# A change to a kernel

A Trainium2 kernel in raw Bass. Each change is traced through the code before it is run; then its result is given, and at the end why.

## The inputs

From the reference program:

~~~python
D_MODEL = 1024
BATCH = 1
SEQ = 1024
DEPTH = 2
N_MIXERS = 2
EPS = 1e-6
A_HEADS = 8
A_HEAD_DIM = D_MODEL // A_HEADS
A_KEY_DIM = A_HEADS * A_HEAD_DIM
A_VAL_DIM = A_HEADS * A_HEAD_DIM
A_QKV_DIM = 2 * A_KEY_DIM + A_VAL_DIM
A_IN_DIM = A_QKV_DIM + A_VAL_DIM + 2 * A_HEADS
CONV_WIDTH = 4
CHUNK = 64
B_HEADS = 8
B_HEAD_DIM = D_MODEL // B_HEADS
B_WIDTH = B_HEADS * B_HEAD_DIM
B_IN_DIM = 4 * B_WIDTH
Q_BLOCK = 128
N_A_LAYERS = (DEPTH + 1) // 2
N_B_LAYERS = DEPTH // 2
kernel_name = 'hybrid_gated_deltanet_stick_breaking'
_drawn_inputs = setup_inputs
def setup_inputs(seed: int = 0) -> dict:
    key = jax.random.key(seed)
    ks = jax.random.split(key, 14)
    f32 = jnp.float32
    x = jax.random.normal(ks[0], (BATCH, SEQ, D_MODEL), f32)
    norm_w = 1.0 + 0.02 * jax.random.normal(ks[1], (DEPTH, D_MODEL), f32)
    a_w_in = jax.random.normal(ks[2], (N_A_LAYERS, D_MODEL, A_IN_DIM), f32) * D_MODEL ** -0.5
    a_conv_w = jax.random.normal(ks[3], (N_A_LAYERS, CONV_WIDTH, A_QKV_DIM), f32) * CONV_WIDTH ** -0.5
    a_a_log = jnp.log(jax.random.uniform(ks[4], (N_A_LAYERS, A_HEADS), f32, 1.0, 16.0))
    dt = jnp.exp(jax.random.uniform(ks[5], (N_A_LAYERS, A_HEADS), f32, np.log(1e-3), np.log(1e-1)))
    a_dt_bias = dt + jnp.log(-jnp.expm1(-dt))
    a_o_norm = 1.0 + 0.02 * jax.random.normal(ks[6], (N_A_LAYERS, A_HEAD_DIM), f32)
    a_w_out = jax.random.normal(ks[7], (N_A_LAYERS, A_VAL_DIM, D_MODEL), f32) * A_VAL_DIM ** -0.5
    b_w_in = jax.random.normal(ks[8], (N_B_LAYERS, D_MODEL, B_IN_DIM), f32) * D_MODEL ** -0.5
    b_w_out = jax.random.normal(ks[9], (N_B_LAYERS, B_WIDTH, D_MODEL), f32) * B_WIDTH ** -0.5
    final_norm_w = 1.0 + 0.02 * jax.random.normal(ks[10], (D_MODEL,), f32)
    return {'x': x, 'norm_w': norm_w, 'a_w_in': a_w_in, 'a_conv_w': a_conv_w, 'a_a_log': a_a_log,
            'a_dt_bias': a_dt_bias, 'a_o_norm': a_o_norm, 'a_w_out': a_w_out,
            'b_w_in': b_w_in, 'b_w_out': b_w_out, 'final_norm_w': final_norm_w}
def setup_inputs(seed=0):
    import zlib
    import numpy as np
    out = dict(_drawn_inputs(seed))
    spreads = {}
    factors = {}
    for name, (base, spread) in spreads.items():
        noise = np.random.default_rng([zlib.crc32(name.encode()), seed]).standard_normal(out[name].shape)
        drawn = base * np.exp(spread * noise) if base else spread * noise
        out[name] = __import__('jax').numpy.asarray(drawn.astype(out[name].dtype))
    for name, factor in factors.items():
        out[name] = (out[name] * factor).astype(out[name].dtype)
    return out
~~~

## The kernel

This version passes the check below. Parts that the changes do not touch are left out, as marked.

~~~python
from contextlib import ExitStack
from math import log
import concourse.bass as bass
from concourse import mybir
ALU = mybir.AluOpType
ACT = mybir.ActivationFunctionType
F32 = mybir.dt.float32
F32R = mybir.dt.float32r
P = 128
D = 1024
T = 1024
KB = D // P
NC = T // P
H = 8
HALF = 512
# ... lines 16 to 42 left out
class Signal:
    def __init__(self, handle, per, credit=0):
        self.handle, self.per, self.credit = handle, per, credit
    def wait(self, eng, rnd, n):
        eng.wait_ge(self.handle, (rnd + self.credit) * self.per + n)
def build(nc, x, norm_w, a_w_in, a_conv_w, a_a_log, a_dt_bias, a_o_norm, a_w_out,
          b_w_in, b_w_out, final_norm_w, out):
    V, A, G, PE = nc.vector, nc.scalar, nc.gpsimd, nc.tensor
# ... lines 51 to 59 left out
    with ExitStack() as ctx:
        def sb(name, shape, dt=F32, stack=ctx):
            return stack.enter_context(nc.sbuf_tensor(name, shape, dt))
        def sem(name):
            return ctx.enter_context(nc.semaphore(name))
        psum = ctx.enter_context(nc.psum_tensor("psum", [P, 8, HALF], F32))
        u_hi = sb("u_hi", [P, KB, T], F32R)
# ... lines 67 to 69 left out
        u_lo = sb("u_lo", [P, KB, T], F32R)
# ... lines 71 to 80 left out
        ident = sb("ident", [P, P])
        ones = sb("ones", [P, P])
        eps_d = sb("eps_d", [P, 1])
        q_scale = sb("q_scale", [P, 1])
        cols = sb("cols", [P, P])
        rsb = sb("rsb", [P, T])
        rs_tok = sb("rs_tok", [P, NC])
        NORM_COL, ONORM_COL = 96, 120
        late_mem = ExitStack()
        late = sb("late", [P, KB - HOME, T], stack=late_mem)
        def xT(cb):
            return home[:, cb, :] if cb < HOME else late[:, cb - HOME, :]
        square_mem = ExitStack()
        sq = sb("sq", [P, 2, T], stack=square_mem)
        acc = sb("acc", [P, T], stack=square_mem)
# ... lines 96 to 101 left out
        x_stage = sb("x_stage", [P, NC, D], stack=norm_mem)
# ... lines 103 to 124 left out
        o_nrm = sd("o_nrm", [P, HALF])
        o_sq = sd("o_sq", [P, HALF])
# ... lines 127 to 135 left out
        after = sb("after", [P, P], F32R, delta_mem)
# ... lines 137 to 166 left out
        t_hi = sb("t_hi", [P, 3, KB // 2, HALF], F32R, attn_mem)
        t_mem = ExitStack()
        t_raw = sb("t_raw", [P, 3, KB // 2, HALF], stack=t_mem)
        t_mem.close()
        t_lo = sb("t_lo", [P, 3, KB // 2, HALF], F32R, attn_mem)
# ... lines 172 to 174 left out
        b12 = o_row[:, :, :].rearrange("p a (c t) -> p (a c) t", t=HALF)
        attn_mem.close()
        def sig(name, per, credit=0):
            return Signal(sem(name), per, credit)
# ... lines 179 to 184 left out
        u_hi_done, u_lo_done = sem("u_hi_done"), sem("u_lo_done")
        res_out, late_in = sem("res_out"), sem("late_in")
        o_out, o_back = [sem(f"o_out{i}") for i in range(2)], [sem(f"o_back{i}") for i in range(H - 1)]
        oe_hi, oe_lo, ol_hi, ol_lo = sem("oe_hi"), sem("oe_lo"), sem("ol_hi"), sem("ol_lo")
        out_done = [sem(f"out_done{i}") for i in range(4)]
        consts, consts_d, consts_a = sem("consts"), sem("consts_d"), sem("consts_a")
# ... lines 191 to 197 stand in the diff
        logit_done = sem("logit_done")
        masks_done, graw_hi = sem("masks_done"), sem("graw_hi")
        gate_pe, gate_dve, gate_act = sem("gate_pe"), sem("gate_dve"), sem("gate_act")
        fin_ready, fin_sum, fin_ln, fin_rs, fin_done = (sem(f"fin_{n}") for n in ("ready", "sum", "ln", "rs", "done"))
# ... lines 202 to 279 left out
        NUMBER = {key: n for n, key in enumerate(SEQ)}
# ... lines 281 to 300 left out
        def split_hi(key):
# ... lines 302 to 307 left out
            A.activation(tiles(w_hi, key), tiles(w_raw, key), ACT.Copy).then_inc(hi_done, 1)
        def split_lo(key):
            G.wait_ge(hi_done, NUMBER[key] + 1)
            G.tensor_tensor(tiles(w_lo, key), tiles(w_raw, key), tiles(w_hi, key).bitcast(F32),
                            ALU.subtract).then_inc(lo_done, 1)
# ... lines 313 to 316 left out
        def products(key, first, last):
            n, by_k, ks = NUMBER[key], key in BY_K, heads_of(key)
            for m in range(first, last):
# ... lines 320 to 329 left out
                if key in U_ROUND and half == 0 and part == 0:
                    PE.wait_ge(u_lo_done, KB * U_ROUND[key] + k + 1)
                if key == ("early", 0) and half == 0 and part == 0:
                    PE.wait_ge(oe_lo, k + 1)
                mm = PE.matmul(psum[:, half], (w_hi, w_hi, w_lo)[part][:, n % 2, k],
                               (u_hi, u_lo, u_hi)[part][:, k, half * HALF:(half + 1) * HALF],
# ... lines 336 to 340 left out
        def last_group(i):
# ... lines 342 to 346 left out
            for k in range(2):
                for part in range(3):
                    mm = PE.matmul(psum[:, i % 2], tiles((w_hi, w_hi, w_lo)[part], key)[:, k, c],
                                   (u_hi, u_lo, u_hi)[part][:, EARLY + k, half * HALF:(half + 1) * HALF],
# ... lines 351 to 357 left out
        def place(p, name):
            return first_of(p) + ORDER.index(name)
# ... lines 360 to 367 left out
        def late_square(cb):
            return sq[:, cb % 2, half_range(cb // 2 % 2)]
# ... lines 370 to 376 left out
        def right(u, t, name, j):
# ... lines 378 to 380 left out
            return u[:, k, half * HALF:(half + 1) * HALF]
        def factor_hi(f):
# ... lines 383 to 385 left out
            else:
                p, name = (f - 4) // 7 + 1, ORDER[(f - 4) % 7]
                if name in ("p5", "p6", "p7", "p3"):
                    A.wait_ge(s_made, 4 * p - 3 + ("p5", "p6", "p7", "p3").index(name))
                A.wait_ge(pair_in[p % 2], 32 * (p // 2 + 1))
                A.wait_ge(pair_ready, 3 if f < 6 else 4 if f < 8 else f - RING + 1)
            A.activation(ring(w_hi, f), left(f), ACT.Copy).then_inc(s_hi, 1)
# ... lines 393 to 415 left out
        def plain_products(first, last):
            for m in range(first, last):
# ... lines 418 to 425 left out
                if part == 0:
                    PE.wait_ge(ub_lo_dve, LO_DVE.index((name, k % HALF_KB)) + 1)
                mm = PE.matmul(psum[:, g % 2], ring((w_hi, w_hi, w_lo)[part], 2 * (g % 2) + k // HALF_KB)[:, k % HALF_KB],
                               right(*((u_hi, t_hi), (u_lo, t_lo), (u_hi, t_hi))[part], name, k % HALF_KB),
# ... lines 430 to 432 left out
        def pair_products(p, first, last):
            for m in range(first, last):
# ... lines 435 to 446 left out
                if p == 1 and part == 0:
                    if (name, j) in LO_DVE:
                        PE.wait_ge(ub_lo_dve, LO_DVE.index((name, j)) + 1)
                    else:
                        PE.wait_ge(ub_lo_pool, LO_POOL.index((name, j)) + 1)
                mm = PE.matmul(pair_bank(p, name), ring((w_hi, w_hi, w_lo)[part], f)[:, j],
                               right(*((u_hi, t_hi), (u_lo, t_lo), (u_hi, t_hi))[part], name, j),
# ... lines 454 to 457 left out
        def tail_products(key, g, cols, ks):
            n = NUMBER[key]
            for k in ks:
                for part in range(3):
                    mm = PE.matmul(psum[:, (g - FIRST["out", 0]) % 2, 0:cols.stop - cols.start],
                                   (w_hi, w_hi, w_lo)[part][:, n % 2, k], (u_hi, u_lo, u_hi)[part][:, k, cols],
                                   start=k == 0 and part == 0, stop=k == KB - 1 and part == 2)
            return mm
        def tail_group(key):
            PE.wait_ge(lo_done, NUMBER[key] + 1)
            PE.wait_ge(proj_taken, FIRST["out", 0] + key[1] - 1 if key in TAIL[2:4] else FIRST[key] - 1)
            tail_products(key, FIRST[key], half_range(int(key[0] == "again")), range(KB)).then_inc(proj_ready, 1)
        SECOND_BANKS = (3, 5)
        SECOND_AT = ((0, 2), (2, 4), (4, 5), (5, 6), (6, 7))
        def second_block(half, first, last):
            if first == 0:
                PE.wait_ge(lo_done, NUMBER["out", 1] + 1)
            for k in range(first, last):
                for part in range(3):
                    mm = PE.matmul(psum[:, SECOND_BANKS[half]], (w_hi, w_hi, w_lo)[part][:, NUMBER["out", 1] % 2, k],
                                   (u_hi, u_lo, u_hi)[part][:, k, half_range(half)],
# ... lines 479 to 481 left out
        QUARTERS = [slice(HALF + i * 2 * P, HALF + (i + 1) * 2 * P) for i in range(2)]
        FIN_BEHIND = {TAIL[9 + n]: n for n in range(4)}
        def in_all(fill):
            return [sum(fill[:s + 1]) for s in range(len(fill))]
# ... lines 486 to 490 left out
        FILLS[H - 1] = (ENDING, sum(FILL_6), [sum(FILL_6) + n for n in in_all(FILL_7)])
        assert FILLS[H - 1][2][-1] == sum(6 * heads_of(key) for key in ENDING)
# ... lines 493 to 503 left out
        def ended(t, s):
            blocks, first, last = fill_range(t, s)
            ends = []
            for key in blocks:
                size = 6 * heads_of(key)
                for half, end in enumerate((size - 3 if key in BY_K else size // 2, size)):
# ... lines 510 to 525 left out
        def half_range(half):
            return slice(half * HALF, (half + 1) * HALF)
        STEP_AT = [sum(sum(STEP_FILL, ())[:n]) for n in range(2 * NC + 1)]
# ... lines 529 to 538 left out
            return min(4, Q_BLOCKS[s] + 1 - 4 * g)
        def half_of(tensor, half):
            return tensor[:, 4 * half:4 * half + 4, :]
        def bank(n, blocks=4):
# ... lines 543 to 548 stand in the diff
        GATE_RAW = 5
        @block.sync
        def _(sp):
            sp.wait_ge(consts_d, 1)
            sp.dma_start(rows[0:NORM_COL, :], a_conv_w[0].rearrange("w (b c) -> (w b) c", c=P)
                         ).then_inc(par_in, 16)
            sp.dma_start(rows[NORM_COL:NORM_COL + 2 * KB, :], norm_w.rearrange("l (b c) -> (l b) c", c=P)
                         ).then_inc(par_in, 16)
            sp.dma_start(rows[ONORM_COL:ONORM_COL + 1, :], a_o_norm).then_inc(par_in, 16)
            for cb in range(KB):
                c = slice(cb * P, (cb + 1) * P)
                sp.dma_start(x_stage[:, :, c], x_v[:, :, c]).then_inc(x_in[cb], 16)
                if cb == 0:
                    load_w(sp, "gate", wa_v[:, :, 4 * D - 112:4 * D + 16])
            def of_a(key):
# ... lines 564 to 571 stand in the diff
            sp.wait_ge(res_out, 16 * (KB - HOME))
            arrive(sp)
            all_arrived(sp, 1)
            sp.dma_start(row_a[:, 0, :], a_a_log.broadcast_to((P, H))).then_inc(row_in, 16)
# ... lines 576 to 578 left out
            def store_o(t, half):
                og_done.wait(sp, t, half + 1)
                sp.dma_start(o_rows[t, :, half_range(half)], o_nrm[:, :]).then_inc(o_out[half], 16)
# ... lines 582 to 605 left out
            for k in range(HOME, KB):
                sp.dma_start(xT(k), resid[0, k]).then_inc(late_in, 16)
            for cb in range(HOME + 1, KB):
                load_next(("early", cb))
            for i in range(2):
                load_w(sp, ("last", i), wao_v[:, EARLY:H, i * HALF:(i + 1) * HALF])
            def load_pair(p):
# ... lines 613 to 619 left out
                for i, col in enumerate(((0, D), (3 * D, 2 * D))[p % 2]):
                    sp.dma_start(raw_of(p)[:, i], wb_v[:, :, col + h * P:col + (h + 1) * P]).then_inc(pair_in[p % 2], 16)
            def store_b(h, part_no):
                half = 1 - part_no
                bo_done.wait(sp, h, part_no + 1)
                sp.dma_start(b_rows[h][:, half_range(half)], o_row[:, h % 2, half_range(half)]).then_inc(o_out[h % 2], 16)
            load_pair(0)
            load_pair(1)
            for k in range(KB):
                sp.wait_ge(proj_taken, LAST_GROUP + KB + k + 1)
                sp.dma_start(resid[1, k], xT(k)).then_inc(res_out, 16)
# ... lines 631 to 648 left out
            for k in (0, 1):
                sp.dma_start(xT(k), resid[1, k]).then_inc(x_in[k], 16)
            all_arrived(sp, 2)
            for k in range(2, KB):
                sp.dma_start(xT(k), resid[1, k]).then_inc(x_in[k], 16)
# ... lines 654 to 664 left out
        def _(pool):
# ... lines 666 to 669 left out
            G.memset(ident[:, :], 0.0).then_inc(consts, 1)
            select(ident[:, :], 0, 1, [[-1, P]], ALU.not_equal, 1.0, 1)
            def add_squares(rnd, cb):
                sq_done.wait(pool, rnd, cb + 1)
                if cb >= 2:
                    acc_done.wait(pool, rnd, cb - 1)
                G.tensor_tensor(acc[:, :], acc[:, :], sq[:, cb % 2], ALU.add).then_inc(acc_done.handle, 1)
# ... lines 677 to 696 left out
                return n
            strict = level[:, 0, :].rearrange("p (a c) -> p a c", c=SMALL)
            select(strict, -1, 1, [[-SMALL, BLOCKS], [-1, SMALL]], ALU.is_ge, 0.0, n)
            select(strict, 0, 1, [[-SMALL, BLOCKS], [0, SMALL]], ALU.is_ge, 0.0, n + 1)
# ... lines 701 to 710 stand in the diff
            n = levels(1, LEVELS, n + 1)
            G.memset(own_block[:, :], 1.0).then_inc(consts, 1)
            blocks_of(own_block[:, :], SMALL, False, n + 1)
            n += 3
# ... lines 715 to 718 left out
            G.tensor_copy(ones_r[:, :], ones[:, :]).then_inc(masks_done, 1)
# ... lines 720 to 741 left out
            def early_lo(k):
                pool.wait_ge(oe_hi, k + 1)
                G.tensor_tensor(u_lo[:, k, :], o_raw[:, k, :], u_hi[:, k, :].bitcast(F32),
                                ALU.subtract).then_inc(oe_lo, 1)
            def prepare(h, s):
# ... lines 747 to 751 left out
                for l, at in enumerate((5, 6, LEVEL_AT[1] + 1, LEVEL_AT[2] + 1)):
# ... lines 753 to 757 left out
            split_lo(("k", 0))
            split_lo(("v", 0))
# ... lines 760 to 762 left out
            split_lo(("q", 1))
            split_lo(("k", 1))
            for t in range(-1, H):
                for s in range(SLOTS):
# ... lines 767 to 771 left out
                    for key in blocks_ended(t, s):
                        if after_next(key)[0] != "out":
                            split_lo(after_next(key))
            def add_b_squares():
                for cb in range(1, KB):
# ... lines 777 to 779 left out
                    r = half_range(0)
                    G.tensor_tensor(acc[:, r], acc[:, r], sq[:, cb % 2, r], ALU.add).then_inc(b_acc, 1)
            def input_lo(name, first=0, last=HALF_KB):
                for j in range(first, last):
                    pool.wait_ge(ub_hi, HI_ORDER.index((name, j)) + 1)
                    src = b12[:, j] if name == "p4" else right(o_raw, t_raw, name, j)
                    G.tensor_tensor(right(u_lo, t_lo, name, j), src, right(u_hi, t_hi, name, j).bitcast(F32),
# ... lines 787 to 819 left out
            split_lo(("out", 0))
            scale_gate(H - 1)
            split_lo(("out", 1))
            arrive(pool)
            all_arrived(pool, 2)
            for key in TAIL[2:]:
                split_lo(key)
        @block.scalar
        def _(act):
# ... lines 829 to 835 stand in the diff
                if name in ("p1", "p2", "p3"):
                    cb = j if name == "p1" else HALF_KB + j
                    if cb >= EARLY:
                        act.wait_ge(proj_ready, LAST_GROUP + KB * (1 if name == "p2" else 2))
                    src = xT(cb)[:, half_range(1 if name == "p3" else 0)]
                    scale = cols[:, NORM_COL + KB + cb:NORM_COL + KB + cb + 1]
# ... lines 842 to 844 left out
                else:
                    act.wait_ge(t_made, T_ORDER.index((name, j)) + 1)
# ... lines 847 to 849 left out
                A.activation(dst, src, ACT.Copy, scale=scale).then_inc(ub_hi, 1)
            def scaled_b12(j):
                A.activation(b12[:, j], xT(j)[:, half_range(1)], ACT.Copy,
                             scale=cols[:, NORM_COL + KB + j:NORM_COL + KB + j + 1]).then_inc(b12_done, 1)
            def b_square(cb):
                r = half_range(0)
                if cb >= 3:
                    act.wait_ge(b_acc, cb - 2)
                A.activation(acc[:, r] if cb == 0 else sq[:, cb % 2, r], xT(cb)[:, r], ACT.Square).then_inc(b_sq, 1)
            def b_square_late(cb):
                if cb == 0:
                    act.wait_ge(b_acc, KB - 1)
# ... lines 862 to 870 stand in the diff
                A.activation(rsb[:, :], banks(2), ACT.Ln, bias=eps_d[:, 0:1], scale=1.0 / D).then_inc(nln_done, 1)
                act.wait_ge(nln_done, rnd + 1)
                A.activation(rsb[:, :], rsb[:, :], ACT.Exp, scale=-0.5).then_inc(nrs_done, 1)
            def output_upper(k):
                if k < H - 1:
                    act.wait_ge(o_back[k], 32 if k < EARLY else 16)
                A.activation(u_hi[:, k, :], o_raw[:, k, :], ACT.Copy).then_inc(u_hi_done, 1)
            def take(key, half, dst):
# ... lines 879 to 904 stand in the diff
            arrive(act)
            split_hi(("k", 0))
            all_arrived(act, 1)
            act.wait_ge(logit_done, 1)
            A.activation(gtmp[:, 0], logits[:, :, 0:H], ACT.Exp, scale=-1.0).then_inc(gate_act, 1)
# ... lines 910 to 914 left out
            A.activation(gtmp[:, 2], gtmp[:, 2], ACT.Exp, scale=-1.0).then_inc(gate_act, 1)
# ... lines 916 to 918 left out
            A.activation(g_parts[:, 0], graw[:, :, :], ACT.Copy).then_inc(graw_hi, 1)
# ... lines 920 to 925 left out
            def square_kq(h):
                for n, s in enumerate((1, 0)):
# ... lines 928 to 934 left out
                    A.activation(sq_kq[n], conv[:, s], ACT.Square).then_inc(sq_ready.handle, 1)
# ... lines 936 to 950 left out
            def norm_scale(t, half):
                osum_ready.wait(act, t, half + 1)
                A.activation(o_rs[:, :], psum[:, 5 if half == 0 else 2], ACT.Ln, bias=eps_d[:, 0:1], scale=1.0 / P
                             ).then_inc(oln_done.handle, 1)
                oln_done.wait(act, t, half + 1)
                A.activation(o_rs[:, :], o_rs[:, :], ACT.Exp, scale=-0.5).then_inc(ors_ready.handle, 1)
            def square_o(t, half):
# ... lines 958 to 962 left out
                A.activation(o_sq[:, :], psum[:, 3], ACT.Square).then_inc(osq_done.handle, 1)
            def late_hi(t, half):
                og_done.wait(act, t, half + 1)
                A.activation(u_hi[:, t, half_range(half)], o_raw[:, t, half_range(half)], ACT.Copy
                             ).then_inc(ol_hi, 1)
            def early_hi(k):
                act.wait_ge(o_back[k], 16)
                A.activation(u_hi[:, k, :], o_raw[:, k, :], ACT.Copy).then_inc(oe_hi, 1)
            def recur(t, s):
                n = s // 3
                if s % 3 == 1:
                    vn_ready.wait(act, t, n + 1)
                    A.activation(v_new[:, :], psum[:, 2, P:2 * P], ACT.Copy).then_inc(vn_done.handle, 1)
# ... lines 976 to 981 left out
            def prepare(h, s):
                c = h % 2
                if s == 0:
                    for n in range(2):
                        sums_ready.wait(act, h, n + 1)
                        A.activation(rs_kq[n], banks(4 + 2 * n), ACT.Ln, bias=eps_d[:, 0:1]
                                     ).then_inc(ln_done.handle, 1)
                if s == 1:
                    for n in range(2):
                        ln_done.wait(act, h, n + 1)
                        A.activation(rs_kq[n], rs_kq[n], ACT.Exp, scale=-0.5,
                                     bias=(0.0, q_scale[:, 0:1])[n]).then_inc(rs_ready.handle, 1)
                if s == 2:
                    for n, (dst, bk) in enumerate(((flat(decT[:, c]), 6), (eg, 4))):
                        args_ready.wait(act, h, n + 1)
                        A.activation(dst, banks(bk), ACT.Exp).then_inc(dec_ready.handle, 1)
                if s == 3:
                    norm_done.wait(act, h, 1)
                    args_ready.wait(act, h, 3)
                    A.activation(flat(dec), banks(4), ACT.Copy).then_inc(dec_ready.handle, 1)
                if s == LEVEL_AT[1] - 1:
                    qg_done.wait(act, h, 1)
                for l in range(1, LEVELS):
                    if s == LEVEL_AT[l] - 1:
                        for g in range(2):
                            inv_mm[g].wait(act, h, 3 * l - 2)
                            rows = changed_rows(l)
                            A.activation(inv[0:rows, g, :, 0:rows], rows_of(4 + 2 * g, l, P)[:, :, 0:rows], ACT.Copy
                                         ).then_inc(inv_ev[g].handle, 1)
                    if s == LEVEL_AT[l]:
                        for g in range(2):
                            inv_mm[g].wait(act, h, 3 * l - 1)
                            A.activation(Xs[0:changed_rows(l), g, :, 0:SIDE], rows_of(4 + 2 * g, l, SIDE), ACT.Copy
# ... lines 1015 to 1065 left out
            def take_plain(g):
                act.wait_ge(pair_ready, g + 1)
                A.activation(b_raw[:, g % 2, half_range(g // 2)], psum[:, g % 2], ACT.Copy).then_inc(pair_act, 1)
            def take_pair(p, name):
# ... lines 1070 to 1079 left out
                A.activation(dst[:, half_range(0)], pair_bank(p, name), ACT.Copy).then_inc(pair_act, 1)
# ... lines 1081 to 1114 left out
            def softplus(h, s, last_weights=False):
                w, slot, bk = (Q_BLOCKS[s] + 1) * P, s % 2, 2 + 2 * (s % 2)
                mask_done.wait(act, h, s + 1)
                A.activation(soft[:, slot, 0:w], banks(bk)[:, 0:w], ACT.Abs).then_inc(soft_a.handle, 1)
# ... lines 1119 to 1121 left out
                A.activation(soft[:, slot, 0:w], soft[:, slot, 0:w], ACT.Exp, scale=-1.0).then_inc(soft_b.handle, 1)
# ... lines 1123 to 1160 left out
            def inverse_rms_of_tokens(n):
# ... lines 1162 to 1164 left out
                A.activation(sq[:, 0], banks(FIN_BANKS[n]), ACT.Square,
                             accum_out=fin_s[:, n, 0:1]).then_inc(fin_sum, 1)
                act.wait_ge(fin_sum, n + 1)
                A.activation(fin_s[:, n, 1:2], fin_s[:, n, 0:1], ACT.Ln, bias=eps_d[:, 0:1], scale=1.0 / D
                             ).then_inc(fin_ln, 1)
                act.wait_ge(fin_ln, n + 1)
                A.activation(fin_s[:, n, 1:2], fin_s[:, n, 1:2], ACT.Exp, scale=-0.5).then_inc(fin_rs, 1)
            for j in range(2, len(TAIL)):
                split_hi(TAIL[j])
                if TAIL[j - 2] in FIN_BEHIND:
                    inverse_rms_of_tokens(FIN_BEHIND[TAIL[j - 2]])
            for n in range(3, NC):
# ... lines 1177 to 1186 stand in the diff
                dst, hi = right(u_lo, t_lo, name, j), right(u_hi, t_hi, name, j).bitcast(F32)
                dve.wait_ge(ub_hi, HI_ORDER.index((name, j)) + 1)
                if name in ("p6", "b12"):
                    V.tensor_tensor(dst, b12[:, j] if name == "b12" else right(o_raw, t_raw, name, j), hi, ALU.subtract).then_inc(ub_lo_dve, 1)
                else:
                    cb = j if name == "p1" else HALF_KB + j
                    col = NORM_COL + KB + cb
                    V.scalar_tensor_tensor(out=dst, in0=xT(cb)[:, half_range(1 if name == "p3" else 0)],
                                           scalar=cols[:, col:col + 1], in1=hi, op0=ALU.mult, op1=ALU.subtract
                                           ).then_inc(ub_lo_dve, 1)
            def difference_t1(j):
                dve.wait_ge(b12_done, j + 1)
                dve.wait_ge(col_done, 1)
                V.scalar_tensor_tensor(out=right(o_raw, t_raw, "p5", j), in0=xT(j)[:, half_range(0)],
                                       scalar=minus_col[:, j:j + 1], in1=b12[:, j], op0=ALU.mult, op1=ALU.add
                                       ).then_inc(t_made, 1)
            def sums_t(j):
                low_col, high_col = NORM_COL + KB + j, NORM_COL + KB + HALF_KB + j
# ... lines 1205 to 1208 left out
                V.scalar_tensor_tensor(out=t3, in0=xT(HALF_KB + j)[:, half_range(1)],
                                       scalar=cols[:, high_col:high_col + 1], in1=b12[:, j],
                                       op0=ALU.mult, op1=ALU.subtract).then_inc(t_made, 1)
                dve.wait_ge(t_made, n + 1)
                V.scalar_tensor_tensor(out=t2, in0=xT(j)[:, half_range(0)], scalar=cols[:, low_col:low_col + 1],
                                       in1=t3, op0=ALU.mult, op1=ALU.add).then_inc(t_made, 1)
                dve.wait_ge(t_made, n + 2)
                V.scalar_tensor_tensor(out=t4, in0=xT(HALF_KB + j)[:, half_range(0)],
                                       scalar=cols[:, high_col:high_col + 1], in1=t2,
                                       op0=ALU.mult, op1=ALU.subtract).then_inc(t_made, 1)
            def take_pair(p, name):
                first = 0 if p % 2 == 0 else 2
                one, two = b_raw[:, first], b_raw[:, first + 1]
                before, after_half = half_range(0), half_range(1)
# ... lines 1223 to 1232 left out
                else:
                    dve.wait_ge(pair_dve, 5 * p - 5 + BY_DVE.index(name))
# ... lines 1235 to 1240 left out
            def output_lower(k):
                dve.wait_ge(u_hi_done, KB + k + 1)
                V.tensor_tensor(u_lo[:, k, :], o_raw[:, k, :], u_hi[:, k, :].bitcast(F32),
                                ALU.subtract).then_inc(u_lo_done, 1)
            def rms_by_tokens(rnd):
                dve.wait_ge(rst_ready, rnd + 1)
                V.tensor_copy(rs_tok[:, :], psum[:, 5, 0:NC]).then_inc(rst_done, 1)
            V.memset(rows[:, :], 0.0).then_inc(consts_d, 1)
            V.memset(ones[:, :], 1.0).then_inc(consts_d, 1)
            V.memset(q_scale[:, :], -0.5 * log(P)).then_inc(consts_d, 1)
# ... lines 1251 to 1269 stand in the diff
                return t.rearrange("p n h -> p h n")
            rms_by_tokens(0)
            dve.wait_ge(rst_done, 1)
            dve.wait_ge(gate_pe, 1)
# ... lines 1274 to 1300 left out
            def conv_tap(h, tap_no):
                s, w = tap_no // 4, tap_no % 4
                col = (3 * w + s) * H + h
                tap, by = raw[:, s % 2, w:w + T], cols[:, col:col + 1]
# ... lines 1305 to 1317 left out
            def take_a(key, half):
# ... lines 1319 to 1334 left out
                V.tensor_tensor(raw[:, slot, 3 + half * HALF:3 + (half + 1) * HALF], psum[:, half],
                                rsb[:, half_range(half)], ALU.mult).then_inc(proj_taken, 1)
            def add_output(cb, group, first_late):
# ... lines 1338 to 1341 left out
                V.tensor_tensor(xT(cb)[:, half_range(half)], psum[:, group % 2], xT(cb)[:, half_range(half)], ALU.add
# ... lines 1343 to 1348 left out
            def late_lo(t, half, n):
                dve.wait_ge(ol_hi, n)
                V.tensor_tensor(u_lo[:, t, half_range(half)], o_raw[:, t, half_range(half)],
                                u_hi[:, t, half_range(half)].bitcast(F32), ALU.subtract
                                ).then_inc(ol_lo, 1)
            def copy_o(t, half):
# ... lines 1355 to 1359 left out
                V.tensor_scalar(o_nrm[:, :], psum[:, 3], cols[:, ONORM_COL:ONORM_COL + 1], None, ALU.mult
                                ).then_inc(o_copied.handle, 1)
            def norm_o(t, half):
# ... lines 1363 to 1368 left out
                if t >= EARLY:
                    dve.wait_ge(proj_ready, FIRST["z", H - 1] + 2)
                    dst = o_raw[:, t, half_range(half)]
                V.tensor_tensor(dst, o_nrm[:, :], z_s[:, half_range(half)], ALU.mult).then_inc(og_done.handle, 1)
# ... lines 1373 to 1407 left out
            def tokens(h, half):
                tok_ready.wait(dve, h, 2 * half + 1)
                for n, (dst, g) in enumerate(((k_tail, 2), (v_beta, 0))):
# ... lines 1411 to 1438 left out
            def prepare(h, s):
                c = h % 2
                if s == 2:
                    for n, (dst, part_no) in enumerate(((kT, 1), (qT, 0))):
# ... lines 1443 to 1475 left out
            V.tensor_reduce(own_col[:, :], ident[:, :].rearrange("p (b c) -> p c b", b=BLOCKS),
# ... lines 1477 to 1482 left out
            for part_no, part in enumerate("qkv"):
# ... lines 1484 to 1488 left out
            for t in range(-1, H):
                for s in range(SLOTS):
# ... lines 1491 to 1502 left out
                    for n, at in enumerate(LATE_AT):
# ... lines 1504 to 1512 left out
            V.tensor_scalar(minus_col[:, :], cols[:, NORM_COL + KB:NORM_COL + KB + HALF_KB], -1.0, None, ALU.mult
# ... lines 1514 to 1541 left out
            def mask(h, s):
                qb = Q_BLOCKS[s]
                diag = banks(2 + 2 * (s % 2))[:, qb * P:(qb + 1) * P]
                sc_ready.wait(dve, h, s + 1)
                V.tensor_tensor(diag, diag, causal[:, :], ALU.min).then_inc(mask_done.handle, 1)
            def softplus_sum(h, s):
                w, slot, bk = (Q_BLOCKS[s] + 1) * P, s % 2, 2 + 2 * (s % 2)
                soft_c.wait(dve, h, s + 1)
                V.scalar_tensor_tensor(out=soft[:, slot, 0:w], in0=banks(bk)[:, 0:w], scalar=0.0,
# ... lines 1551 to 1558 left out
            def exponent(h, s):
                w, slot, bk = (Q_BLOCKS[s] + 1) * P, s % 2, 2 + 2 * (s % 2)
                scan_done.wait(dve, h, s + 1)
                V.tensor_tensor(stick[:, slot, 0:w], banks(bk)[:, 0:w], stick[:, slot, 0:w],
                                ALU.subtract).then_inc(arg_done.handle, 1)
            def copy_aT(h, s, g):
                if (s, g) not in GROUPS:
                    return
                i, n = GROUPS.index((s, g)), group_size(s, g)
                at_ready.wait(dve, h, i + 1)
                V.tensor_copy(aT[:, s % 2, 4 * g:4 * g + n], bank(6, n)).then_inc(at_done.handle, 1)
            def gate_out(h, part_no):
                half = 1 - part_no
                t = slice(half * HALF, (half + 1) * HALF)
# ... lines 1573 to 1653 left out
            def add_block(key, half):
# ... lines 1655 to 1659 left out
                V.tensor_tensor(xT(cb)[:, half_range(half)], psum[:, bk],
                                xT(cb)[:, half_range(half)], ALU.add).then_inc(proj_taken, 1)
            def normalise(n):
# ... lines 1663 to 1667 left out
                V.scalar_tensor_tensor(out=fin_o[:, n % 4], in0=banks(FIN_BANKS[n]), scalar=fin_s[:, n, 1:2],
# ... lines 1669 to 1676 left out
            for i in range(2):
                g = FIRST[TAIL[-1]] + i
                dve.wait_ge(proj_ready, g + 1)
                V.tensor_tensor(xT(KB - 1)[:, QUARTERS[i]], psum[:, (g - FIRST["out", 0]) % 2, 0:2 * P],
                                xT(KB - 1)[:, QUARTERS[i]], ALU.add).then_inc(proj_taken, 1)
                if i == 0:
                    normalise(3)
            for n in range(4, NC):
                normalise(n)
# ... lines 1686 to 1696 stand in the diff
                for n in range(NC):
# ... lines 1698 to 1723 stand in the diff
            rms_to_tokens(0)
            pe.wait_ge(proj_taken, 2)
            for n in range(NC):
                mm = PE.transpose(gate_bank[:, n, :], gate_T[:, n * P:(n + 1) * P], ident[:, :])
# ... lines 1728 to 1735 left out
            for i, m in enumerate((upto, after, ones)):
# ... lines 1737 to 1745 left out
            def sum_squares_o(t, half):
                osq_done.wait(pe, t, half + 1)
                PE.matmul(psum[:, 5 if half == 0 else 2], ones[:, :], o_sq[:, :], start=True, stop=True
# ... lines 1749 to 1783 left out
            def prepare(h, s):
                c = h % 2
                if s == 0:
# ... lines 1787 to 1790 left out
                    for n in range(2):
                        sq_ready.wait(pe, h, n + 1)
                        for half in range(2):
                            mm = PE.matmul(psum[:, 4 + 2 * n + half], ones[:, :], sq_kq[n][:, half_range(half)],
# ... lines 1795 to 1805 left out
                if s == 3:
                    dec_ready.wait(pe, h, 2)
                    for n in range(NC):
                        mm = PE.transpose(psum[:, 4 + n // 4, n % 4 * P:(n % 4 + 1) * P], decT[:, c, n, :], ident[:, :])
# ... lines 1810 to 1821 left out
                if s in (12, 22):
# ... lines 1823 to 1825 left out
                    for n, src in enumerate((flat(kT[:, c]), conv[:, 2])):
                        for i in range(4):
                            blk = 4 * half + i
                            mm = PE.transpose(psum[:, ((5, 7), (4, 6))[half][n], i * P:(i + 1) * P],
                                              src[:, blk * P:(blk + 1) * P], ident[:, :])
                        mm.then_inc(tok_ready.handle, 1)
                for l in range(1, LEVELS):
                    if s == LEVEL_AT[l] - 1:
                        for g in range(2):
# ... lines 1835 to 1838 left out
                            for i in range(4):
                                rows = changed_rows(l)
                                n = P if l < LEVELS - 1 else SIDE
                                mm = PE.transpose(psum[0:rows, 4 + 2 * g, i * P:i * P + n], invT[0:n, c, 4 * g + i, 0:rows],
                                                  ident[0:n, 0:n])
# ... lines 1844 to 1881 left out
            def late_squares(first, last):
                for cb in range(first, last):
                    pe.wait_ge(b_sq, KB + cb + 1)
                    PE.matmul(psum[:, 3], ones[:, :], late_square(cb), start=cb == 0, stop=cb == KB - 1).then_inc(b_sum, 1)
                if last == KB:
                    PE.matmul(psum[:, 2], ones[:, :], acc[:, half_range(0)], start=True, stop=True).then_inc(nsum_ready, 1)
# ... lines 1888 to 1898 left out
            def scores(h, s):
                w, bk, qb = (Q_BLOCKS[s] + 1) * P, 2 + 2 * (s % 2), Q_BLOCKS[s]
                for c in range(0, w, HALF):
                    n = min(HALF, w - c)
                    mm = PE.matmul(psum[:, bk + c // HALF, 0:n], b_q[:, qb * P:(qb + 1) * P],
                                   b_k[:, c:c + n], start=True, stop=True)
                mm.then_inc(sc_ready.handle, 1)
            def transpose_a(h, s, g):
                if (s, g) not in GROUPS:
                    return
                i, n = GROUPS.index((s, g)), group_size(s, g)
# ... lines 1910 to 1913 left out
                for blk in range(4 * g, 4 * g + n):
                    mm = PE.transpose(psum[:, 6, blk % 4 * P:(blk % 4 + 1) * P],
                                      stick[:, s % 2, blk * P:(blk + 1) * P], ident[:, :])
                mm.then_inc(at_ready.handle, 1)
            def weigh(h, s):
                qb = Q_BLOCKS[s]
                t = slice(qb % 4 * P, (qb % 4 + 1) * P)
                at_done.wait(pe, h, sum(gs <= s for gs, _ in GROUPS))
# ... lines 1922 to 1929 left out
            def transpose_v(h, half):
# ... lines 1931 to 1936 left out
                for i in range(4):
                    n = 4 * half + i
                    mm = PE.transpose(psum[:, 7, i * P:(i + 1) * P],
                                      b_raw[:, 3, n * P:(n + 1) * P], ident[:, :])
# ... lines 1941 to 1988 left out
            def transpose_tokens(n):
# ... lines 1990 to 1995 left out
                for cb in range(KB):
                    mm = PE.transpose(psum[:, FIN_BANKS[n] + cb // 4, cb % 4 * P:(cb % 4 + 1) * P],
                                      xT(cb)[:, n * P:(n + 1) * P], ident[:, :])
# ... lines 1999 to 2030 left out
~~~

## The check

Each version is built for the chip and then run in the instruction-level simulator with its race detector on. The run must end, and the outputs must be finite and agree with the reference within bounds. A version can fail by a data race, a semaphore race, a deadlock, NaN or inf, wrong values, a read of memory that it has not written, or a refusal by the build. The simulator fills memory that was never written with NaN and refuses most reads of bytes that still belong to an earlier tile.

## Change 1, to the kernel above

~~~diff
--- before.py
+++ after.py
@@ -191,7 +191,7 @@
         cols_ready, cols_done = sem("cols_ready"), sem("cols_done")
         xt_ready = sem("xt_ready")
         xt_act, xt_dve = sem("xt_act"), sem("xt_dve")
-        sq_done, acc_done = sig("sq_done", KB), sig("acc_done", KB - 1)
+        sq_done, acc_done = sig("sq_done", KB), sig("acc_done", KB - 2)
         nsum_ready, nln_done, nrs_done = sem("nsum_ready"), sem("nln_done"), sem("nrs_done")
         u_free = sem("u_free")
         rst_ready, rst_done = sem("rst_ready"), sem("rst_done")
@@ -543,6 +543,9 @@
             return psum[:, n, 0:blocks * P].rearrange("p (a b) -> p a b", a=blocks)
         def banks(n):
             return psum[:, n:n + 2, :].rearrange("p a b -> p (a b)")
+        ACT_HOME = (2, 5)
+        def turned(cb):
+            return banks(2 + 2 * (cb % 3))
         FIN_BANKS = (2, 4, 6, 2, 4, 6, 0, 2)
         gate_bank = banks(2).rearrange("p (n c) -> p n c", n=NC)
         CONSTS_A = 11 + 3 * LEVELS
@@ -564,8 +567,8 @@
                 c = "qkvz".index(key[0]) * D + key[1] * P
                 return wa_v[:, :, c:c + P]
             load_w(sp, ("q", 0), of_a(("q", 0)))
-            sp.wait_ge(xt_act, KB)
-            sp.wait_ge(xt_dve, KB)
+            sp.wait_ge(xt_act, len(ACT_HOME))
+            sp.wait_ge(xt_dve, KB - len(ACT_HOME))
             for k in range(HOME, KB):
                 sp.dma_start(resid[0, k], xT(k)).then_inc(res_out, 16)
             load_w(sp, ("k", 0), of_a(("k", 0)))
@@ -701,10 +704,9 @@
             select(strict, SMALL - 1, -1, [[SMALL, BLOCKS], [0, SMALL]], ALU.is_ge, 0.0, n + 2)
             n += 3
             split_lo("gate")
-            for cb in range(1, KB):
+            for cb in range(1, KB - 1):
                 add_squares(0, cb)
-                if cb == KB - 2:
-                    split_lo(("q", 0))
+            split_lo(("q", 0))
             arrive(pool)
             all_arrived(pool, 1)
             G.memset(raw[:, :, 0:3], 0.0).then_inc(consts, 1)
@@ -829,7 +831,7 @@
             def square(rnd, cb):
                 if cb >= 3:
                     acc_done.wait(act, rnd, cb - 2)
-                A.activation(acc[:, :] if cb == 0 else sq[:, cb % 2], xT(cb), ACT.Square
+                A.activation(acc[:, :] if cb == 0 else sq[:, cb % 2], turned(cb), ACT.Square
                              ).then_inc(sq_done.handle, 1)
             def input_hi(name, j):
                 dst, src, scale = right(u_hi, t_hi, name, j), right(o_raw, t_raw, name, j), 1.0
@@ -862,9 +864,9 @@
                 if cb >= 4:
                     act.wait_ge(b_sum, cb - 3)
                 A.activation(late_square(cb), xT(cb)[:, half_range(1)], ACT.Square).then_inc(b_sq, 1)
-            def u_upper(rnd, cb):
-                col = NORM_COL + KB * rnd + cb
-                A.activation(u_hi[:, cb, :], xT(cb), ACT.Copy, scale=cols[:, col:col + 1]
+            def u_upper(cb):
+                act.wait_ge(xt_ready, cb + 1)
+                A.activation(u_hi[:, cb, :], turned(cb), ACT.Copy, scale=cols[:, NORM_COL + cb:NORM_COL + cb + 1]
                              ).then_inc(u_hi_done, 1)
             def inverse_rms(rnd):
                 act.wait_ge(nsum_ready, rnd + 1)
@@ -879,26 +881,17 @@
                 act.wait_ge(proj_ready, FIRST[key] + half + 1)
                 A.activation(dst, psum[:, half], ACT.Copy).then_inc(proj_taken, 1)
             A.preload_act_table_set(LN_EXP)
-            def transposed(cb):
-                if cb % 2 == 0:
-                    for half in range(2):
-                        act.wait_ge(xt_ready, 2 * cb + half + 1)
-                        A.activation(xT(cb)[:, half_range(half)], psum[:, (2 * cb + half) % 6 + 2],
-                                     ACT.Copy).then_inc(xt_act, 1)
-                    act.wait_ge(xt_act, cb + 2)
-                else:
-                    act.wait_ge(xt_dve, cb + 1)
             act.wait_ge(cols_done, 1)
             for cb in range(KB):
-                transposed(cb)
-                u_upper(0, cb)
+                u_upper(cb)
                 square(0, cb)
+                if cb in ACT_HOME:
+                    A.activation(xT(cb), turned(cb), ACT.Copy).then_inc(xt_act, 1)
                 if cb == 0:
                     split_hi("gate")
                 if cb == KB - 2:
                     split_hi(("q", 0))
             act.wait_ge(consts_d, 4)
-            act.wait_ge(xt_ready, 2 * KB)
             for half in range(2):
                 take("gate", half, gate_T[:, half_range(half)])
             inverse_rms(0)
@@ -1177,10 +1170,9 @@
                 inverse_rms_of_tokens(n)
         @block.vector
         def _(dve):
-            def u_lower(rnd, cb):
-                col = NORM_COL + KB * rnd + cb
-                dve.wait_ge(u_hi_done, KB * rnd + cb + 1)
-                V.scalar_tensor_tensor(out=u_lo[:, cb, :], in0=xT(cb), scalar=cols[:, col:col + 1],
+            def u_lower(cb):
+                dve.wait_ge(u_hi_done, cb + 1)
+                V.scalar_tensor_tensor(out=u_lo[:, cb, :], in0=turned(cb), scalar=cols[:, NORM_COL + cb:NORM_COL + cb + 1],
                                        in1=u_hi[:, cb, :].bitcast(F32), op0=ALU.mult, op1=ALU.subtract
                                        ).then_inc(u_lo_done, 1)
             def input_lo(name, j):
@@ -1251,19 +1243,12 @@
             V.memset(eps_d[:, :], EPS).then_inc(consts_d, 1)
             dve.wait_ge(cols_ready, 1)
             V.tensor_copy(cols[:, :], psum[:, 0, 0:P]).then_inc(cols_done, 1)
-            def transposed(cb):
-                if cb % 2 == 1:
-                    for half in range(2):
-                        dve.wait_ge(xt_ready, 2 * cb + half + 1)
-                        V.tensor_copy(xT(cb)[:, half_range(half)],
-                                      psum[:, (2 * cb + half) % 6 + 2]).then_inc(xt_dve, 1)
             dve.wait_ge(cols_done, 1)
             for cb in range(KB):
-                if cb == 0:
-                    dve.wait_ge(xt_act, 2)
-                if cb < KB - 1:
-                    transposed(cb + 1)
-                u_lower(0, cb)
+                if cb not in ACT_HOME:
+                    dve.wait_ge(xt_ready, cb + 1)
+                    V.tensor_copy(xT(cb), turned(cb)).then_inc(xt_dve, 1)
+                u_lower(cb)
             arrive(dve)
             all_arrived(dve, 1)
             def by_head(t):
@@ -1686,11 +1671,13 @@
         @block.tensor
         def _(pe):
             def block_sum(rnd):
-                acc_done.wait(pe, rnd, KB - 1)
+                acc_done.wait(pe, rnd, KB - 2)
                 pe.wait_ge(consts_d, 2)
-                for half in range(2):
-                    mm = PE.matmul(psum[:, 2 + half], ones[:, :], acc[:, half * HALF:(half + 1) * HALF],
-                                   start=True, stop=True)
+                for n, part in enumerate((acc[:, :], sq[:, (KB - 1) % 2])):
+                    if n == 1:
+                        sq_done.wait(pe, rnd, KB)
+                    for half in range(2):
+                        mm = PE.matmul(psum[:, 2 + half], ones[:, :], part[:, half_range(half)], start=n == 0, stop=n == 1)
                 mm.then_inc(nsum_ready, 1)
             def rms_to_tokens(rnd):
                 pe.wait_ge(nrs_done, rnd + 1)
@@ -1698,26 +1685,29 @@
                     mm = PE.matmul(psum[:, 5, n:n + 1], rsb[:, n * P:(n + 1) * P], ident[:, 0:1],
                                    start=True, stop=True)
                 mm.then_inc(rst_ready, 1)
+            def turned_free(cb):
+                pe.wait_ge(u_lo_done, cb + 1)
+                sq_done.wait(pe, 0, cb + 1)
+                by_act = sum(c <= cb for c in ACT_HOME)
+                if by_act:
+                    pe.wait_ge(xt_act, by_act)
+                pe.wait_ge(xt_dve, cb + 1 - by_act)
             pe.wait_ge(consts, 2)
             pe.wait_ge(par_in, 48)
             PE.transpose(psum[:, 0, 0:P], rows[:, :], ident[:, :]).then_inc(cols_ready, 1)
             pe.wait_ge(cols_done, 1)
             for cb in range(KB):
                 pe.wait_ge(x_in[cb], 16)
-                for half in range(2):
-                    n = 2 * cb + half
-                    if n >= 6:
-                        m = n - 6
-                        pe.wait_ge((xt_act, xt_dve)[m // 2 % 2], 2 * (m // 4) + m % 2 + 1)
-                    for i in range(4):
-                        mm = PE.transpose(psum[:, n % 6 + 2, i * P:(i + 1) * P],
-                                          x_stage[:, 4 * half + i, cb * P:(cb + 1) * P], ident[:, :])
-                    mm.then_inc(xt_ready, 1)
+                if cb >= 3:
+                    turned_free(cb - 3)
+                for n in range(NC):
+                    mm = PE.transpose(psum[:, 2 + 2 * (cb % 3) + n // 4, n % 4 * P:(n % 4 + 1) * P],
+                                      x_stage[:, n, cb * P:(cb + 1) * P], ident[:, :])
+                mm.then_inc(xt_ready, 1)
                 if cb >= 3:
                     products("gate", 6 * (cb - 3), 6 * (cb - 2))
             products("gate", 6 * (KB - 3), 6 * KB)
-            pe.wait_ge(xt_act, KB)
-            pe.wait_ge(xt_dve, KB)
+            turned_free(KB - 2)
             block_sum(0)
             arrive(pe)
             products(("q", 0), 0, MMS)
~~~

### Trace

1. Hunks in order.
- H1: `acc_done` per round KB-1 → KB-2 (7 → 6).
- H2: `ACT_HOME = (2, 5)`; `turned(cb)` = `banks(2 + 2*(cb%3))`, a [128, 1024] fp32 view of two PSUM banks.
- H3: SP waits `xt_act` ≥ 2 and `xt_dve` ≥ 6 before storing `resid[0,k]`.
- H4: Pool `add_squares` for cb 1..6; `split_lo(("q",0))` after the loop.
- H5: ScalarE `square` reads `turned(cb)`.
- H6: ScalarE `u_upper` waits `xt_ready` ≥ cb+1 and reads `turned(cb)`.
- H7: ScalarE `transposed` removed; copy into `xT(cb)` for cb 2, 5; wait `xt_ready` ≥ 16 removed.
- H8: VectorE `u_lower` reads `turned(cb)` as `in0`.
- H9: VectorE copies `turned(cb)` into `xT(cb)` for cb not in (2, 5), behind `xt_ready`.
- H10: `block_sum` accumulates `acc` and `sq[:,1]` into banks 2, 3.
- H11: `turned_free`; eight transposes and one `xt_ready` increment per cb; `turned_free(KB-2)` before `block_sum`.

2. Banks (H2, H11). cb 0, 3, 6 → banks 2, 3; cb 1, 4, 7 → banks 4, 5; cb 2, 5 → banks 6, 7. The transpose writes bank `2 + 2*(cb%3) + n//4`, columns `n%4*128` on, so token block n lands at flat columns n*128..n*128+127 of `turned(cb)`. All 1024 columns are written before `xt_ready` reaches cb+1. The Trainium skill, "TensorE: Matmul & The Clock Gate", states that matmuls start and end in program order, so the one increment on the last transpose covers all eight.

3. Operands. ScalarE and VectorE may read PSUM. `u_lower` has one PSUM tensor input (`in0`), while `in1` is `u_hi` in SBUF and the scalar is in SBUF. The passing code already hands two-bank `banks()` views to both engines (`inverse_rms`, `normalise`), and the types are fp32 throughout. Nothing printed breaks an operand rule.

4. Counts (H1, H3, H4). Pool increments `acc_done` for cb 1..6: 6, equal to the new `per`. `block_sum` waits 6. `square(0,7)` waits `acc_done` ≥ 5, the add of cb 5, which frees `sq[:,1]`. `square(0,6)` waits 4, which frees `sq[:,0]`. `xt_act` gets 2 increments and `xt_dve` 6 (cb 0, 1, 3, 4, 6, 7); SP's waits match. `xt_ready` totals 8, and the removed wait for 16 would have hung, so its removal agrees. Other uses of these semaphores in omitted lines are not printed.

5. Write after read, `turned_free(cb-3)`.
- cb=3, `turned_free(0)`: `u_lo_done` ≥ 1 (implies `u_upper(0)`), `sq_done` ≥ 1, by_act 0, `xt_dve` ≥ 1. All four readers of banks 2, 3 are done.
- cb=5, `turned_free(2)`: by_act 1, `xt_act` ≥ 1, `xt_dve` ≥ 2. The ScalarE copy of cb 2 is covered.
- cb=7, `turned_free(4)`: `xt_act` ≥ 1, `xt_dve` ≥ 4 (cb 0, 1, 3, 4).
- Final `turned_free(6)`: `u_lo_done` ≥ 7, `sq_done` ≥ 7, `xt_act` ≥ 2, `xt_dve` ≥ 5 (cb 0, 1, 3, 4, 6). Banks 2, 3 are free for `block_sum`.
TensorE never overwrites a pair under a reader in this loop.

6. Deadlock? TensorE at cb=3 needs `square(0,0)`, `u_lower(0)` and the VectorE copy of cb 0, all behind `xt_ready` ≥ 1. `products("gate", 0, 6)` needs `split_hi("gate")` (ScalarE after cb 0) and `split_lo("gate")` (Pool before its loop). `square(0,3)` needs Pool's add of cb 1, behind `sq_done` ≥ 2. `split_lo(("q",0))` needs `split_hi(("q",0))`, issued at cb 6. Every wait points to an earlier cb; the waits inside `split_hi` and `products` are partly left out. No cycle is visible.

7. Sum (H10). `acc` holds squares of cb 0..6 and `sq[:,1]` holds cb 7, waited by `sq_done` ≥ 8. Order: bank 2 start, bank 3 start, bank 2 add, bank 3 add. A start clears bits of its own bank only, so both groups add properly. The total covers all eight blocks.

8. Two readers on one bank, trip cb=0. TensorE raises `xt_ready` to 1.
- ScalarE: `act.wait_ge(xt_ready, cb + 1)` then `A.activation(u_hi[:, cb, :], turned(cb), ACT.Copy, ...)` reads banks 2, 3, all 128 partitions.
- VectorE: `dve.wait_ge(xt_ready, cb + 1)` then `V.tensor_copy(xT(cb), turned(cb))` reads banks 2, 3, all 128 partitions.
Does anything order the two? Before its copy VectorE waits only on `cols_ready`, `cols_done` and `xt_ready`; its first wait on a ScalarE semaphore, `u_hi_done` ≥ 1, comes after the copy. ScalarE waits on `cols_done` and `xt_ready` only. One increment releases both reads. The Trainium skill, "PSUM — Partial Sum Buffer", states that two different engines on the same bank and quadrant at once raise `PSUM_COLLISION`, a ScalarE read against a VectorE read included, and that colliding readers mostly get wrong data. The suspicion stands: an unordered pair on banks 2, 3.

9. Second pair, same trip. `u_lower(0)` waits `u_hi_done` ≥ 1 and reads `turned(0)`. ScalarE's next instruction after `u_upper(0)` is `square(0,0)`, which has no wait for cb < 3 and also reads `turned(0)`. `u_lower` does not wait on `sq_done`, and `square` does not wait on `u_lo_done` or `xt_dve`. Both start as `u_upper(0)` finishes.

10. Middle and last trips. cb=2 (banks 6, 7): VectorE makes no copy, but `u_lower(2)` is unordered against `square(0,2)` and the ScalarE copy into `xT(2)`. cb=7 (banks 4, 5): both pairs of steps 8 and 9 recur. In the removed code each bank had one reader, ScalarE for even cb and VectorE for odd, and the other reads went to `xT` in SBUF; the change removes that separation on every trip.

11. Removed waits at the tail. The old `xt_dve` ≥ KB covered the last block. Now TensorE passes `block_sum` knowing ScalarE finished cb 7 (`sq_done` ≥ 8) but with `u_lo_done` ≥ 7 only. `rms_to_tokens(0)` writes `psum[:, 5, n:n+1]`, part of `turned(7)`. Between them `products(("q",0), 0, MMS)` holds `PE.wait_ge(u_lo_done, KB*U_ROUND[key]+k+1)`, which closes this at k=7 if the key is in `U_ROUND`; that definition is left out. The gate transposes into banks 2, 3 follow `nrs_done`, after `inverse_rms` read them.

12. `take("gate", ...)` keeps its `proj_ready` wait on banks 0, 1, so the dropped `xt_ready` wait leaves its read ordered. SP's stores of `xT(k)` follow all eight copies, whose increments sit on the copying instructions.

13. Weighing. Counts, values, operands and write-after-read order close in steps 2 to 7. The fault in steps 8 to 10 is structural: no semaphore separates ScalarE's and VectorE's reads of the same banks and quadrants, on any schedule, from cb=0 on. It comes before the possible bank 5 matter of step 11. The pair is read against read, so the remaining doubt is whether the check counts it; by the skill's rule it is a bank conflict. The forecast is a data race, first on banks 2, 3 between `u_upper(0)` and the VectorE copy of `turned(0)`.

Verdict before the run: it fails with a data race (chance of passing: 22 in 100).

### Result

The version failed with a data race.

~~~text
PsumBankConflict: PSUM bank conflict (core 0): Activation READ(psum) and the earlier DVE READ(psum) both use PSUM bank 2, partitions 0-31, and nothing orders them: the earlier instruction is DVE instruction #6 and engine Activation is only synchronized with DVE instructions through #5.
Prior Instruction I-3321 : DVE TensorCopy wait:S[xt_ready]>=1 out=[dt.float32@home_set:[[5120, 128], [1, 1024]]] in=[dt.float32@psum_set+1024:[[4096, 128], [1, 1024]]]  update:S[xt_dve]++1
Current Instruction I-1156 : ACT Activation wait:S[xt_ready]>=1 out=[dt.float32r@u_hi_set:[[8192, 128], [1, 1024]]] in=[dt.float32@psum_set+1024:[[4096, 128], [1, 1024]], 0, dt.float32@cols_set+96:[[128, 128], [1, 1]], 0] func=ActivationFunctionType.Copy  update:S[u_hi_done]++1
~~~

## Trying a fix

Step 8 found this fault. I-1156 is `u_upper(0)`, I-3321 the VectorE copy of `turned(0)`; each waits only for `xt_ready` of at least 1, on bank 2. Step 9's `square`/`u_lower` pair and step 10's home copies need ordering too. VectorE must start on each pair after ScalarE's last read.

~~~diff
--- before.py
+++ after.py
@@ -1246,5 +1246,8 @@
             dve.wait_ge(cols_done, 1)
             for cb in range(KB):
-                if cb not in ACT_HOME:
+                sq_done.wait(dve, 0, cb + 1)
+                if cb in ACT_HOME:
+                    dve.wait_ge(xt_act, ACT_HOME.index(cb) + 1)
+                else:
                     dve.wait_ge(xt_ready, cb + 1)
                     V.tensor_copy(xT(cb), turned(cb)).then_inc(xt_dve, 1)
~~~

`square(0, cb)` follows `u_upper(cb)` on ScalarE, so its `sq_done` count covers both reads; `xt_act` counts 1 and 2 cover the home copies of blocks 2 and 5. Reuse of a pair stays behind `turned_free`. No cycle appears: ScalarE needs VectorE only for block cb-3, and Pool needs neither new wait. The remaining doubt is bank 5 after block 7, likely covered by the `u_lo_done` waits in the gate products, and the left-out lines. Chance of passing: 86 in 100.

The patched version passed the check.

The pass confirms that the two waits close the bank conflict and that no second fault shows in the simulator; the patched version was not run on a chip. It cures the fault and keeps the direct reads of `turned(cb)`. It gives up the overlap of the two engines on one block. The "must" of the try is too strict: each pair of reads in one bank needs an order, in either direction, and ScalarE first is the order that this patch chose. The kept `xt_ready` wait is implied by `sq_done`. The bank 5 doubt rested on left-out lines; no test isolated either wait.

## Why change 1 failed

The rule comes from the Trainium skill, "PSUM — Partial Sum Buffer": two different engines on one bank and quadrant at once collide, a read against a read included. In the original kernel each transposed block of x in PSUM had one reading engine, chosen by `cb % 2`, and the other reads went to `xT` in SBUF.

On a chip the result would be at risk too wherever the two reads overlap: that page reports status 1004 and mostly wrong data for colliding readers (not run here).

The trace in hindsight. Steps 8 to 10 decided it, and they hold. Step 11 slips: it says that TensorE passes `block_sum` "with `u_lo_done` ≥ 7 only". It overlooks `products("gate", 6 * (KB - 3), 6 * KB)`, which stands before `block_sum` and reads `u_lo` of k=7, so that call must already have waited for `u_lower(7)` (by the printed `u_lo_done` wait, if "gate" is in the left-out `U_ROUND`). Bank 5 is then free earlier than the step says. Step 3's "fp32 throughout" passes over `u_hi` and `u_lo`, which are `F32R`; nothing hangs on it. Step 6's "Every wait points to an earlier cb" is not exact: `u_lower(cb)` waits for `u_upper(cb)`, and `add_squares(0, cb)` for `square(0, cb)`, of the same block. Those waits run one way only, so they make no cycle.

The result settles the doubt of step 13: the check counts a read against a read as a bank conflict. The further pairs of steps 9 and 10 were not reported, and the patched version orders them by the `sq_done` and `xt_act` waits. Step 6 rested partly on left-out waits in `split_hi` and `products`. The patched version leaves the tail lines unchanged, so the bank 5 matter of step 11 raised no conflict in the simulator.

To carry over. When a change lets ScalarE and VectorE both read the same PSUM bank and quadrant, check that semaphores order each such pair of reads, in either direction; a shared wait on the producer's semaphore releases both at once.
